# A change to a kernel

A Trainium2 kernel in Tile for eight cores. Each change is traced through the code before it is run; then its result is given, and at the end why.

## The inputs

From the reference program:

~~~python
D_MODEL = 2048
BATCH = 1
SEQ = 512
DEPTH = 1
CHUNK = 64
GDN_HEAD_DIM = 128
GDN_WIDTH = D_MODEL // 2
GDN_HEADS = GDN_WIDTH // GDN_HEAD_DIM
SC_WIDTH = D_MODEL - GDN_WIDTH
GDN_CONV = 4
SC_CONV = 3
FFN_CONV = 3
N_MEM = 256
XATTN_HEADS = 4
XATTN_HEAD_DIM = D_MODEL // XATTN_HEADS
D_FF = ((8 * D_MODEL // 3 + 255) // 256) * 256
N_MIX_IN = 4 * GDN_WIDTH + 2 * GDN_HEADS + 3 * SC_WIDTH
EPS = 1e-6
kernel_name = 'hybrid_gdn_shortconv_memxattn_convffn'
_drawn_inputs = setup_float32
def setup_float32(seed: int = 0) -> dict:
    key = jax.random.key(0)
    ks = jax.random.split(key, 24)
    L, D = DEPTH, D_MODEL
    out_scale = (3 * DEPTH) ** -0.5
    def normal(k, shape, std):
        return jax.random.normal(k, shape, jnp.float32) * std
    def gain(k, shape):
        return 1.0 + normal(k, shape, 0.02)
    dt = jnp.exp(jax.random.uniform(ks[6], (L, GDN_HEADS), jnp.float32,
                                    math.log(1e-3), math.log(1e-1)))
    return {
        'x': normal(ks[0], (BATCH, SEQ, D), 1.0),
        'mem': normal(ks[1], (BATCH, N_MEM, D), 1.0),
        'mix_norm': gain(ks[2], (L, D)),
        'w_mix_in': normal(ks[3], (L, D, N_MIX_IN), D ** -0.5),
        'gdn_conv': normal(ks[4], (L, GDN_CONV, 3 * GDN_WIDTH), GDN_CONV ** -0.5),
        'gdn_a_log': jnp.log(jax.random.uniform(ks[5], (L, GDN_HEADS), jnp.float32, 1.0, 16.0)),
        'gdn_dt_bias': dt + jnp.log(-jnp.expm1(-dt)),
        'gdn_out_norm': gain(ks[7], (L, GDN_HEAD_DIM)),
        'sc_conv': normal(ks[8], (L, SC_CONV, SC_WIDTH), SC_CONV ** -0.5),
        'w_mix_out': normal(ks[9], (L, D, D), D ** -0.5 * out_scale),
        'xattn_norm': gain(ks[10], (L, D)),
        'mem_norm': gain(ks[11], (L, D)),
        'w_xq': normal(ks[12], (L, D, D), D ** -0.5),
        'w_xk': normal(ks[13], (L, D, D), D ** -0.5),
        'w_xv': normal(ks[14], (L, D, D), D ** -0.5),
        'w_xo': normal(ks[15], (L, D, D), D ** -0.5 * out_scale),
        'ffn_norm': gain(ks[16], (L, D)),
        'w_ffn_up': normal(ks[17], (L, D, 2 * D_FF), D ** -0.5),
        'ffn_conv': normal(ks[18], (L, FFN_CONV, 2 * D_FF), FFN_CONV ** -0.5),
        'w_ffn_down': normal(ks[19], (L, D_FF, D), D_FF ** -0.5 * out_scale),
        'final_norm': gain(ks[20], (D,)),
    }
def setup_float32(seed=0):
    import zlib
    import numpy as np
    out = dict(_drawn_inputs(seed))
    spreads = {}
    factors = {'mix_norm': 3.627,
     'gdn_out_norm': 24.706,
     'xattn_norm': 8.0,
     'mem_norm': 8.0,
     'ffn_norm': 21.286,
     'final_norm': 8.252}
    for name, (base, spread) in spreads.items():
        noise = np.random.default_rng([zlib.crc32(name.encode()), seed]).standard_normal(out[name].shape)
        drawn = base * np.exp(spread * noise) if base else spread * noise
        out[name] = __import__('jax').numpy.asarray(drawn.astype(out[name].dtype))
    for name, factor in factors.items():
        out[name] = (out[name] * factor).astype(out[name].dtype)
    return out
def setup_inputs():
    return {k: jnp.asarray(v).astype(jnp.bfloat16) for k, v in setup_float32(0).items()}
~~~

## The kernel

This version passes the check below. Parts that the changes do not touch are left out, as marked.

~~~python
import numpy as np
import ml_dtypes
import concourse.tile as tile
import concourse.bass as bass
from concourse import mybir
AX = ("core_a", "core_b", "hbm")
ALU = mybir.AluOpType
AF = mybir.ActivationFunctionType
BF = mybir.dt.bfloat16
F32 = mybir.dt.float32
I32 = mybir.dt.int32
XYZ = mybir.AxisListType
G8 = [list(range(8))]
NW = 7
NX = 5
EPS = 1e-6
DFF = 5632
def input_shard_spec():
    return {
        "sc_conv": (None, None, AX),
        "w_mix_out": (None, None, AX),
        "xattn_norm": (None, AX),
        "ffn_norm": (None, AX),
        "final_norm": (AX,),
        "w_xk": (None, None, AX),
        "w_xv": (None, None, AX),
        "w_xo": (None, None, AX),
        "w_xq": (None, None, ("core_a", "core_b")),
        "w_ffn_down": (None, None, AX),
        "gdn_a_log": (None, AX),
        "gdn_dt_bias": (None, AX),
    }
def _tables():
    j = np.arange(128)[:, None]
    i = np.arange(128)[None, :]
    mats = [(i == j), (i >= j)]
    for m in range(7):
        b = 1 << m
        mats.append((j // (2 * b) == i // (2 * b)) & (j % (2 * b) < b) & (i % (2 * b) >= b))
    return np.stack([m.astype(np.float32) for m in mats], axis=1)
def kernel(tc, ins, outs):
    with tc.block(schedule_with_timeline_sim=True):
        _body(tc, ins, outs)
def _body(tc, ins, outs):
    nc = tc.nc
    V, S, T, D = nc.vector, nc.scalar, nc.tensor, nc.sync
# ... lines 47 to 51 left out
    pid = D.partition_id()
    vpid = V.partition_id()
    from contextlib import ExitStack, nullcontext
    es = ExitStack()
    sb = es.enter_context(tc.sbuf_pool(name="sb", bufs=1))
    pp = es.enter_context(tc.psum_pool(name="pp", bufs=1))
    def ps_mm(shape=(128, 512), dt=F32, nm="mm"):
        return pp.tile(list(shape), dt, tag="mm", bufs=3, name=nm)
    def ps_g(shape=(128, 512), dt=F32, nm="g"):
        return pp.tile(list(shape), dt, tag="g", bufs=3, name=nm)
    def ps_h(half, shape=(128, 512), dt=F32, nm="h"):
        return pp.tile(list(shape), dt, tag="h%d" % half, bufs=1, name=nm)
    def wt(shape, nm):
        return sb.tile(shape, BF, tag="W", bufs=NW, name=nm)
    nx = [0]
    def exchange(dst, src, rearrange=False):
        nx[0] += 1
        with tc.collective(replica_groups=G8, shared_outs=[dst], sems=1, stream="x%d" % (nx[0] % 4)) as cc:
            if rearrange:
                inc = cc.remote_dma_broadcast_einops(dst, src, remote_sem=cc.sems[0], rearrange="R p S f -> S p R f")
            else:
                inc = cc.remote_dma_broadcast_einops(dst, src, remote_sem=cc.sems[0], repeat="R p f -> S p R f")
            cc.wait_inc(cc.sems[0], inc, acquire=[dst])
    x = ins["x"][0]
    wm = ins["w_mix_in"][0].rearrange("(k p) n -> p k n", p=128)
    xv = x.rearrange("(a p) d -> p a d", p=128)
    xr = []
    wqkv = [wt([128, 8, 3, 128], "wqkv0"), wt([128, 8, 3, 128], "wqkv1")]
    wqs = wm[:, :, 0:3072].rearrange("p k (g c) -> p k g c", g=3)
    tbb = sb.tile([128, 9, 128], BF, name="tbb")
    tbf = sb.tile([128, 2, 128], F32, name="tbf")
    rows = sb.tile([128, 128], BF, name="rows")
    rowc = sb.tile([32, 128], BF, name="rowc")
    V.memset(rows[:], 0.0)
    V.memset(rowc[:], 0.0)
    rowm = sb.tile([32, 128], BF, name="rowm")
    P = nc.gpsimd
    ppid = P.partition_id()
    S.dma_start(out=tbb[:, 0:2, :], in_=tab_bf[:, 0:2, :])
    S.dma_start(out=rowm[0:16, :], in_=ins["mix_norm"][0].rearrange("(r c) -> r c", c=128))
    S.dma_start(out=rowm[16:32, :], in_=ins["mem_norm"][0].rearrange("(r c) -> r c", c=128))
    gcv = ins["gdn_conv"][0].rearrange("t (g c) -> t g c", g=3)
    fcv = ins["ffn_conv"][0]
    P.dma_start(out=tbf[:], in_=tab_f[:, :, :])
    for t4 in range(4):
        P.dma_start(out=rowc[3 * t4:3 * t4 + 3, :], in_=gcv[t4, :, bass.ds(ppid * 128, 128)])
    alog = sb.tile([128, 2], BF, name="alog")
    P.dma_start(out=alog[:, 0:1], in_=ins["gdn_a_log"][:, :].broadcast_to([128, 1]))
    P.dma_start(out=alog[:, 1:2], in_=ins["gdn_dt_bias"][:, :].broadcast_to([128, 1]))
    P.dma_start(out=rowc[12:15, :], in_=ins["sc_conv"][0])
    P.dma_start(out=rowc[15:16, :], in_=ins["gdn_out_norm"][:, :])
    P.dma_start(out=rows[47:49, :], in_=ins["xattn_norm"][0].rearrange("(r c) -> r c", c=128))
    P.dma_start(out=rows[49:51, :], in_=ins["ffn_norm"][0].rearrange("(r c) -> r c", c=128))
    for t3 in range(3):
        for gu in range(2):
            P.dma_start(out=rows[52 + 15 * gu + 5 * t3:57 + 15 * gu + 5 * t3, :],
                        in_=fcv[t3, bass.ds(ppid * 704 + gu * DFF, 640)].rearrange("(i c) -> i c", c=128))
    for gu in range(2):
        P.dma_start(out=rows[82:85, 64 * gu:64 * gu + 64], in_=fcv[:, bass.ds(ppid * 704 + gu * DFF + 640, 64)])
    P.dma_start(out=tbb[:, 2:9, :], in_=tab_bf[:, 2:9, :])
    wab = sb.tile([128, 16, 2, 8], BF, name="wab")
    def ldx(c):
        t = sb.tile([128, 4, 512], BF, tag="X", bufs=NX, name="xr")
        D.dma_start(out=t[:], in_=xv[:, :, c * 512:(c + 1) * 512])
        xr.append(t)
    def ldw(c):
        for k in range(4 * c, 4 * c + 4):
            D.dma_start(out=wqkv[k // 8][:, k % 8], in_=wqs[:, k, :, bass.ds(pid * 128, 128)])
    ldx(0)
    ldw(0)
    ldx(1)
    ldw(1)
    ldx(2)
    ldx(3)
    D.dma_start(out=wab[:].rearrange("p k g h -> p k (g h)"), in_=wm[:, :, 4096:4112])
    ldw(2)
    ldw(3)
    wzs = [wt([128, 8, 4, 128], "wzs0"), wt([128, 8, 4, 128], "wzs1")]
    for k in range(16):
        D.dma_start(out=wzs[k // 8][:, k % 8, 0, :], in_=wm[:, k, bass.ds(3072 + pid * 128, 128)])
    mraw = []
    for a in range(2):
        t = sb.tile([128, 2048], BF, tag="X", bufs=NX, name="mraw")
        D.dma_start(out=t[:], in_=ins["mem"][0, a * 128:(a + 1) * 128, :])
        mraw.append(t)
    def ldp(t, src, n):
        v = src.rearrange("(k p) n -> p k n", p=128)
        for i in range(4):
            D.dma_start(out=t[:, 4 * i:4 * i + 4, :], in_=v[:, 4 * i:4 * i + 4, :])
    wk = wt([128, 16, 256], "wk")
    ldp(wk, ins["w_xk"][0], 256)
    wv = wt([128, 16, 256], "wv")
    ldp(wv, ins["w_xv"][0], 256)
    for k in range(16):
        D.dma_start(out=wzs[k // 8][:, k % 8, 1:4, :],
                    in_=wm[:, k, 4112:7184].rearrange("p (g c) -> p g c", g=3)[:, :, bass.ds(pid * 128, 128)])
    ident = tbb[:, 0, :]
    NEG = tbb[:, 1, :]
    identf = tbf[:, 0, :]
    Uf = tbf[:, 1, :]
    onesb = sb.tile([128, 128], BF, name="onesb")
    onesf = sb.tile([128, 128], F32, name="onesf")
    V.memset(onesb[:], 1.0)
    V.memset(onesf[:], 1.0)
    cc_ = sb.tile([128, 4], F32, name="consts")
    V.memset(cc_[:, 0:1], EPS)
    V.memset(cc_[:, 1:2], 1.0)
    V.memset(cc_[:, 2:3], EPS * 512.0)
    V.memset(cc_[:, 3:4], float(np.log(512.0 ** -0.5)))
    eps_c, one_c, qeps_c, lsc_c = (cc_[:, i:i + 1] for i in range(4))
    col = sb.tile([128, 85], F32, name="col")
    mps = ps_g((128, 32), BF, "mps")
    T.transpose(mps[:], rowm[:], ident[0:32, 0:32])
    V.tensor_copy(col[:, 15:47], mps[:])
    RSH = ALU.logical_shift_right
    def rsq(dst, src, n, scale, eps, add=None, tag="rsq"):
        w = sb.tile([128, 4, 4], F32, tag=tag, bufs=2, name="rsq")
        v, y, t, hv = (w[:, i, 0:n] for i in range(4))
        if add is None:
            V.tensor_scalar(v, src, scale, eps, ALU.mult, ALU.add)
        else:
            V.scalar_tensor_tensor(v, src, scale, add, ALU.mult, ALU.add)
        yi, vi = w[:, 1, 0:n].bitcast(I32), w[:, 0, 0:n].bitcast(I32)
        V.tensor_scalar(yi, vi, 1, None, RSH)
        V.tensor_scalar(hv, v, -0.5, None, ALU.mult)
        V.tensor_scalar(yi, yi, -1, 0x5F3759DF, ALU.mult, ALU.add)
        for it in range(2):
            if n <= 2:
                for i in range(n):
                    V.tensor_scalar(t[:, i:i + 1], y[:, i:i + 1], y[:, i:i + 1], hv[:, i:i + 1], ALU.mult, ALU.mult)
            else:
                V.tensor_tensor(t, y, y, ALU.mult)
                V.tensor_tensor(t, t, hv, ALU.mult)
            V.scalar_tensor_tensor(dst if it == 1 else y, t, 1.5, y, ALU.add, ALU.mult)
        return v
    def after(inst, target):
        tc.add_manual_dep(inst.ins, target.ins.name,
                          mybir.DependencyInfo(mybir.DependencyClass.NoSync, mybir.DependencyReason.DATA),
                          reason="issue order")
        return inst
    def lnrs(dst, srcs, scale, biases, tmp, behind=None):
        o = 0
        for src, b in zip(srcs, biases):
            n = src.shape[-1]
            i_ = S.activation(tmp[:, o:o + n], src, AF.Ln, bias=b, scale=scale)
            if behind is not None:
                after(i_, behind)
            o += n
        return S.activation(dst, tmp[:, 0:o], AF.Exp, scale=-0.5)
    def cl(i):
        return col[:, i:i + 1]
    xT = [sb.tile([128, 8, 516], BF, tag="xT", bufs=2, name="xT%d" % i) for i in range(2)]
    def xTk(k):
        return xT[k // 8][:, k % 8, 0:512]
    ssq = sb.tile([128, 4, 4], F32, name="ssq")
    junk = sb.tile([128, 1024], BF, name="junk")
    V.memset(junk[:], 0.0)
    S.preload_act_table_set("natural_log_exp_and_others")
    wrm = ps_mm(nm="warm")
    for i in range(7):
        T.matmul(wrm[:], onesb[:], junk[:, 0:512], start=True, stop=True)
    ccp = ps_g((128, 32), BF, "ccp")
    bap = ps_h(0, (128, 8), F32, "bap")
    wabo = sb.tile([128, 16, 2], BF, name="wabo")
    def badot(k):
        for a in range(4):
            T.matmul(bap[:, 2 * a:2 * a + 2], xTk(k)[:, a * 128:(a + 1) * 128], wabo[:, k, :],
                     start=(k == 0 and a == 0), stop=(k == 15 and a == 3))
    qkv_ps = [ps_mm(nm="qkv%d" % g) for g in range(3)]
    def transp(c):
        for kk in range(4):
            k = 4 * c + kk
            tp = ps_g((128, 512), BF, "tp")
            for a in range(4):
                T.transpose(tp[:, a * 128:(a + 1) * 128], xr[c][:, a, kk * 128:(kk + 1) * 128], ident)
            if kk % 2 == 0:
                V.tensor_scalar(xTk(k), tp[:], cl(15 + k), None, ALU.mult)
            else:
                S.activation(xTk(k), tp[:], AF.Copy, scale=cl(15 + k))
    def squares(c):
        for a in range(4):
            if a < 2:
                S.activation(junk[:, 0:512], xr[c][:, a, :], AF.Square, accum_out=ssq[:, a, c:c + 1])
            else:
                V.scalar_tensor_tensor(junk[:, 512:1024], xr[c][:, a, :], 1.0, xr[c][:, a, :], ALU.mult, ALU.mult,
                                       accum_out=ssq[:, a, c:c + 1])
    def qkv(c):
        for k in range(4 * c, 4 * c + 4):
            for g in (1, 0, 2):
                T.matmul(qkv_ps[g][:], wqkv[k // 8][:, k % 8, g, :], xTk(k), start=(k == 0), stop=False)
    dgw = sb.tile([128, 15, 128], BF, name="dgw")
    transp(0)
    qkv(0)
    transp(1)
    squares(0)
    qkv(1)
    T.transpose(ccp[:], rowc[:], ident[0:32, 0:32])
    V.tensor_copy(col[:, 0:15], ccp[:, 0:15])
    V.tensor_scalar(col[:, 51:52], ccp[:, 15:16], 0.5, None, ALU.mult)
    for i in (1, 4, 7, 10, 0, 3, 6, 9, 2, 5, 8, 11, 12, 13, 14):
        nc.gpsimd.tensor_scalar(dgw[:, i, :], ident, cl(i), 0.5 if i < 12 else 1.0, ALU.mult, ALU.mult)
    transp(2)
    squares(1)
    squares(2)
    transp(3)
    squares(3)
    V.tensor_copy(wabo[:], wab[:, :, :, bass.ds(vpid, 1)].rearrange("p k g h -> p k (g h)"))
    for k in range(16):
        badot(k)
    for g in (1, 0, 2):
        for k in range(8, 16):
            T.matmul(qkv_ps[g][:], wqkv[k // 8][:, k % 8, g, :], xTk(k), start=False, stop=(k == 15))
    def rowbc(colap, n, nm, mk=ps_g):
        dg = sb.tile([128, n, 128], F32, tag="dgk" if n == 4 else "dg", bufs=1, name="dg_" + nm)
        for i in range(n):
            V.tensor_scalar(dg[:, i, :], identf, colap[:, i:i + 1], None, ALU.mult)
        ps = mk(nm="rb_" + nm)
        T.matmul(ps[:, 0:n * 128], onesf[:], dg[:].rearrange("p n c -> p (n c)"), start=True, stop=True)
        return ps[:, 0:n * 128]
    with tc.high_priority():
        rstd = sb.tile([128, 4], F32, name="rstd")
        V.tensor_reduce(rstd[:], ssq[:], XYZ.X, ALU.add)
        rl = sb.tile([128, 4], F32, name="rl")
        lnrs(rstd[:], [rstd[:]], 1.0 / 2048, [eps_c], rl)
        rb = rowbc(rstd[:], 4, "x")
        rbc = sb.tile([128, 512], F32, name="rbc")
        S.activation(rbc[:], rb, AF.Copy)
    lp = es.enter_context(tc.sbuf_pool(name="mid", bufs=1))
    es_g = ExitStack()
    gp = es_g.enter_context(tc.sbuf_pool(name="gdn", bufs=1))
    def gt(nm, dt=BF, shape=(128, 512), **kw):
        return gp.tile(list(shape), dt, name=nm, **kw)
    def c4(t):
        return t[:].rearrange("p (c i) -> p c i", c=4)
    def bc4(colap):
        return colap.unsqueeze(2).to_broadcast([128, 4, 128])
    hp = tc.high_priority
    with hp():
        sm = sb.tile([128, 72], F32, name="sm")
        def sv(i, n=4):
            return sm[:, i:i + n]
        ba = sm[:, 0:8].rearrange("p (a g) -> p a g", g=2)
        V.tensor_tensor(ba, bap[:].rearrange("p (a g) -> p a g", g=2), rstd[:].unsqueeze(2).to_broadcast([128, 4, 2]), ALU.mult)
        al = sb.tile([128, 2], F32, name="al")
        V.tensor_copy(al[:], alog[:])
        V.tensor_scalar(ba[:, :, 1], ba[:, :, 1], al[:, 1:2], None, ALU.add)
        negA = sb.tile([128, 1], F32, name="negA")
        S.activation(negA[:], al[:, 0:1], AF.Exp)
        sp = sm[:, 8:16].rearrange("p (a g) -> p a g", g=2)
        S.activation(sv(8, 8), sv(0, 8), AF.Abs)
        S.activation(sv(8, 8), sv(8, 8), AF.Exp, scale=-1.0)
        S.activation(sv(8, 8), sv(8, 8), AF.Ln, bias=one_c)
        V.scalar_tensor_tensor(sv(16), ba[:, :, 0], 0.0, sp[:, :, 0], ALU.min, ALU.subtract)
        S.activation(sv(16), sv(16), AF.Exp)
        V.scalar_tensor_tensor(sv(20), ba[:, :, 1], 0.0, sp[:, :, 1], ALU.max, ALU.add)
        V.tensor_scalar(sv(20), sv(20), negA[:, 0:1], -1.0, ALU.mult, ALU.mult)
        beta, gl_ = sv(16), sv(20)
# ... lines 309 to 317 left out
        gbm = ps_g(nm="gbm")
        T.matmul(gbm[:], ident, NEG.unsqueeze(1).to_broadcast([128, 4, 128]), start=True, stop=False)
        T.matmul(gbm[:], onesf[:], Ug[:].rearrange("p c i -> p (c i)"), start=False, stop=True)
        gbp = ps_g(nm="gbp")
# ... lines 322 to 335 left out
    pr_ = sb.tile([128, 516], BF, name="pr")
    with hp():
        for g in (1, 0, 2):
# ... lines 339 to 346 left out
            S.activation(th[:], cp[:], AF.Tanh)
            V.scalar_tensor_tensor(s[:], th[:], 1.0, cp[:], ALU.add, ALU.mult)
            sil[g] = s
        qs, ks, vs = sil
# ... lines 351 to 358 left out
        for c in range(4):
            T.matmul(kkp[:, c * 128:(c + 1) * 128], c4(ks)[:, c, :], c4(ks)[:, c, :], start=True, stop=True)
        V.tensor_scalar(sv(48), nkp[:], EPS, None, ALU.add)
        V.reciprocal(sv(44), sv(48))
        V.tensor_tensor(sv(44), sv(44), beta, ALU.mult)
        s1 = sv(44)
        AT = gt("AT", BF, (128, 4, 128))
        MT = {}
        def level(m, h, eng):
            MT[m, h] = gt("MT%d" % m, BF, (128, 2, 128), tag="MT%d" % m)
            eng.tensor_tensor(MT[m, h][:], AT[:, 2 * h:2 * h + 2, :],
                              tbb[:, 2 + m, :].unsqueeze(1).to_broadcast([128, 2, 128]), ALU.mult)
        for c in range(4):
            V.scalar_tensor_tensor(AT[:, c, :], kkp[:, c * 128:(c + 1) * 128], s1[:, c:c + 1], dTm[:, c, :], ALU.mult, ALU.mult)
        X, Y, tz = [], [], {}
        idb = ident.unsqueeze(1).to_broadcast([128, 2, 128])
        for m in range(1, 7):
            tz[m] = gt("tz%d" % m, BF, (128, 2, 128))
            nc.gpsimd.memset(tz[m][:], 0.0)
        for h in range(2):
            X.append(gt("X%d" % h, BF, (128, 2, 128)))
            Y.append(gt("Y%d" % h, BF, (128, 2, 128)))
        opr = []
        def operands():
# ... lines 383 to 388 left out
            for c in range(4):
                T.transpose(vp[:, c * 128:(c + 1) * 128], c4(vs)[:, c, :], ident)
            vr = gt("vr", BF, (128, 4, 128))
            for c in range(4):
                S.activation(vr[:, c, :], c4(vp)[:, c, :], AF.Copy, scale=irk[:, c:c + 1])
            knp = ps_g((128, 512), BF, "knp")
            for c in range(4):
                T.transpose(knp[:, c * 128:(c + 1) * 128], c4(ks)[:, c, :], ident)
            kg = gt("kg", BF, (128, 4, 128))
            kd = gt("kd", BF, (128, 4, 128))
            for c in range(4):
                S.activation(kg[:, c, :], c4(knp)[:, c, :], AF.Copy, scale=eg[:, c:c + 1])
            V.tensor_tensor(kd[:], c4(knp), bc4(ekd), ALU.mult)
            qkp = ps_g(nm="qkp")
# ... lines 403 to 411 left out
            nq = sv(52)
            V.tensor_scalar(nq, nqp[:], EPS, EPS * 128.0, ALU.add, ALU.mult)
            return vr, kg, kd, atT, qdT, nq, ns1
        def inverse(h):
            level(0, h, V)
            level(1, h, V)
            for m in range(2, 7):
                level(m, h, nc.gpsimd)
            def mk(n, nm, alt=1):
                return ps_g((128, n), F32, nm) if h == 0 else ps_h(alt, (128, n), F32, nm)
            m1 = mk(256, "m1")
            for c in range(2):
                T.matmul(m1[:, c * 128:(c + 1) * 128], MT[0, h][:, c, :], ident, start=True, stop=True)
            V.tensor_tensor(X[h][:], idb, m1[:].rearrange("p (c i) -> p c i", c=2), ALU.subtract)
            V.tensor_tensor(Y[h][:], idb, MT[0, h][:], ALU.subtract)
            for m in range(1, 7):
                b = 1 << m
                if h == 0 and m == 3:
                    opr.append(operands())
                def blk(t, half):
                    return t.rearrange("p c (n t b) -> p (c n) t b", t=2, b=b)[:, :, half, :]
                def blk1(t, half):
                    return t.rearrange("p (n t b) -> p n t b", t=2, b=b)[:, :, half, :]
                def cmp_(ps):
                    return ps.rearrange("p (n b) -> p n b", b=b)
                tp_ = mk(128, "t1")
                for c in range(2):
                    T.matmul(cmp_(tp_[:, c * 64:(c + 1) * 64]), MT[m, h][:, c, :], blk1(X[h][:, c, :], 0), start=True, stop=True)
                t1 = tz[m]
                S.activation(blk(t1[:], 0), cmp_(tp_[:]), AF.Copy, scale=-1.0)
                if m < 6:
                    xp = mk(128, "xp", 0)
                    for c in range(2):
                        T.matmul(cmp_(xp[:, c * 64:(c + 1) * 64]), Y[h][:, c, :], blk1(t1[:, c, :], 0), start=True, stop=True)
                    V.tensor_tensor(blk(X[h][:], 0), cmp_(xp[:]), blk(X[h][:], 0), ALU.add)
                yp = mk(128, "yp")
                for c in range(2):
                    T.matmul(cmp_(yp[:, c * 64:(c + 1) * 64]), t1[:, c, :], blk1(Y[h][:, c, :], 1), start=True, stop=True)
                V.tensor_tensor(blk(Y[h][:], 1), cmp_(yp[:]), blk(Y[h][:], 1), ALU.add)
        inverse(0)
        vr, kg, kd, atT, qdT, nq, ns1 = opr[0]
    inverse(1)
    memT = wt([128, 16, 256], "memT")
    for k4 in range(4):
        tp = ps_mm((128, 4, 256), BF, "mtp")
        for i in range(4):
            k = 4 * k4 + i
            for a in range(2):
                T.transpose(tp[:, i, a * 128:(a + 1) * 128], mraw[a][:, k * 128:(k + 1) * 128], ident)
        for i in range(4):
            k = 4 * k4 + i
            if i % 2:
                V.tensor_scalar(memT[:, k, :], tp[:, i, :], cl(31 + k), None, ALU.mult)
            else:
                S.activation(memT[:, k, :], tp[:, i, :], AF.Copy, scale=cl(31 + k))
    def proj(j):
        ps = ps_mm(nm="pj")
        for k in range(16):
            T.matmul(ps[:], wzs[k // 8][:, k % 8, j, :], xTk(k), start=(k == 0), stop=(k == 15))
        return ps
    zps = proj(0)
    V.tensor_tensor(zt[:], zps[:], rbc[:], ALU.mult)
    thz = gt("thz", F32, tag="f2k", bufs=2)
    tz_ = S.activation(thz[:], zt[:], AF.Tanh, scale=0.5)
    lnset = after(S.preload_act_table_set("natural_log_exp_and_others"), tz_)
    sz = gt("sz")
    V.scalar_tensor_tensor(sz[:], thz[:], 1.0, zt[:], ALU.add, ALU.mult)
    kr = sb.tile([128, 8, 512], BF, tag="KR", bufs=1, name="kr")
    vr2 = sb.tile([128, 8, 512], BF, tag="VR", bufs=1, name="vr2")
    mine = sb.tile([128, 4, 256], BF, tag="dgk", bufs=1, name="minekv")
    for i, w_ in enumerate((wk, wv)):
        for j in range(2):
            ps = ps_mm((128, 256), F32, "kv")
            for k in range(16):
                T.matmul(ps[:], w_[:, k, j * 128:(j + 1) * 128], memT[:, k, :], start=(k == 0), stop=(k == 15))
            S.activation(mine[:, 2 * i + j, :], ps[:], AF.Copy)
        exchange((kr, vr2)[i][:], mine[:, 2 * i:2 * i + 2, :].rearrange("p j s -> p (j s)"))
    msq = sb.tile([128, 4], F32, name="msq")
    mrs = sb.tile([128, 2], F32, name="mrs")
    for a in range(2):
        for e in range(2):
            S.activation(junk[:], mraw[a][:, e * 1024:(e + 1) * 1024], AF.Square, accum_out=msq[:, 2 * a + e:2 * a + e + 1])
    V.tensor_reduce(mrs[:], msq[:].rearrange("p (a e) -> p a e", e=2), XYZ.X, ALU.add)
    lnrs(mrs[:], [mrs[:]], 1.0 / 2048, [eps_c], msq, lnset)
    rbm = sb.tile([128, 256], F32, name="rbm")
    S.activation(rbm[:], rowbc(mrs[:], 2, "m", lambda nm: ps_mm(nm=nm)), AF.Copy)
    kh = sb.tile([128, 2, 512], BF, name="kh")
    V.tensor_tensor(kh[:].rearrange("p r (j m) -> p r j m", j=2),
                    kr[:].rearrange("p (h r) (j m) -> p h r j m", r=2, j=2)[:, bass.ds(vpid // 2, 1)].rearrange("p h r j m -> p (h r) j m"),
                    rbm[:].unsqueeze(1).unsqueeze(1).to_broadcast([128, 2, 2, 256]), ALU.mult)
    V.memset(pr_[:, 0:4], 0.0)
    scr = [None, None]
    def shortconv(h, mk):
        hs = slice(h * 256, h * 256 + 256)
        def proj(j):
            ps = mk((128, 256), F32, "pj")
            for k in range(16):
                T.matmul(ps[:], wzs[k // 8][:, k % 8, j, :], xTk(k)[:, hs], start=(k == 0), stop=(k == 15))
            t = sb.tile([128, 256], BF if j > 1 else F32, tag="sc%d" % j, bufs=1, name="sc%d" % j)
            V.tensor_tensor(t[:], ps[:], rbc[:, hs], ALU.mult)
            return t
        tc_, th_ = proj(2), proj(3)
        V.tensor_tensor(pr_[:, 4 + h * 256:260 + h * 256], tc_[:], th_[:], ALU.mult)
        tb_ = proj(1)
        cv = mk((128, 256), F32, "cv")
        for t3 in range(3):
            T.matmul(cv[:], dgw[:, 12 + t3, :], pr_[:, 2 + t3 + h * 256:258 + t3 + h * 256], start=(t3 == 0), stop=(t3 == 2))
        ysc = sb.tile([128, 256], BF, tag="ysc", bufs=2, name="ysc")
        V.tensor_tensor(ysc[:], tb_[:], cv[:], ALU.mult)
        t = sb.tile([128, 8, 256], BF, tag="SC", bufs=2, name="scr")
        exchange(t[:], ysc[:])
        scr[h] = t
    shortconv(0, ps_mm)
    shortconv(1, ps_mm)
    cps = ps_mm((128, 128), BF, "cps")
    T.transpose(cps[:, 0:85], rows[0:85, :], ident[0:85, 0:85])
    V.tensor_copy(col[:, 47:51], cps[:, 47:51])
    V.tensor_copy(col[:, 52:85], cps[:, 52:85])
    wmo = wt([128, 16, 256], "wmo")
    ldp(wmo, ins["w_mix_out"][0], 256)
    xown = sb.tile([128, 4, 256], BF, name="xown")
    D.dma_start(out=xown[:], in_=xv[:, :, bass.ds(pid * 256, 256)])
    wo = wt([128, 16, 256], "wo")
    ldp(wo, ins["w_xo"][0], 256)
    wq = [wt([128, 8, 512], "wq%d" % i) for i in range(2)]
    for i in range(2):
        for q in range(4):
            D.dma_start(out=wq[i][:, 2 * q:2 * q + 2, :],
                        in_=ins["w_xq"][0].rearrange("(k p) n -> p k n", p=128)[:, 8 * i + 2 * q:8 * i + 2 * q + 2, :])
    ygr = []
    gm = cl(51)
    wT = gt("wT", BF, (128, 4, 128))
    ost = gt("ost", F32, (128, 8))
    st8 = [None, None]
    ops = {}
    def scan(h):
# ... lines 548 to 554 left out
        V.tensor_tensor(ub[:], up_[:].rearrange("p (c i) -> p c i", c=2),
                        s1[:, 2 * h:2 * h + 2].unsqueeze(2).to_broadcast([128, 2, 128]), ALU.mult)
        S.activation(wT[:, 2 * h:2 * h + 2, :], wp_[:].rearrange("p (c i) -> p c i", c=2), AF.Copy)
        for c in (2 * h, 2 * h + 1):
            Sf, Sb = st8
            vn = gt("vn", BF, (128, 128), tag="vn", bufs=2)
            if c == 0:
                V.tensor_copy(vn[:], ub[:, 0, :])
            else:
                pw = ps_g((128, 128), F32, "pw")
                T.matmul(pw[:], wT[:, c, :], Sb[:], start=True, stop=True)
                V.scalar_tensor_tensor(vn[:], pw[:], ns1[:, c:c + 1], ub[:, c % 2, :], ALU.mult, ALU.add)
            if c < 3:
                pS = ps_g((128, 128), F32, "pS")
# ... lines 569 to 571 left out
                if c == 0:
                    V.tensor_copy(Sbn[:], pS[:])
                    S.activation(Sfn[:], pS[:], AF.Copy)
                else:
                    V.scalar_tensor_tensor(Sbn[:], Sf[:], egl[:, c:c + 1], pS[:], ALU.mult, ALU.add)
                    V.scalar_tensor_tensor(Sfn[:], Sf[:], egl[:, c:c + 1], pS[:], ALU.mult, ALU.add)
                st8[:] = Sfn, Sbn
            o_ps = ps_g((128, 128), F32, "o")
# ... lines 580 to 583 left out
    def scanout(h):
        for c in (2 * h, 2 * h + 1):
            so = gt("so", BF, (128, 128), tag="so", bufs=2)
            S.activation(so[:], ops[c][:], AF.Square, accum_out=ost[:, c:c + 1])
        lnrs(ost[:, 4 + 2 * h:6 + 2 * h], [ost[:, 2 * h + c:2 * h + c + 1] for c in range(2)], 1.0 / 128,
             [nq[:, 2 * h + c:2 * h + c + 1] for c in range(2)], gt("lno", F32, (128, 2), tag="lno", bufs=2), lnset)
        yt = ps_g((128, 256), BF, "yt")
        for c in (2 * h, 2 * h + 1):
            on = gt("on", BF, (128, 128), tag="on", bufs=2)
            V.tensor_scalar(on[:], ops[c][:], ost[:, 4 + c:5 + c], None, ALU.mult)
            T.transpose(yt[:, (c % 2) * 128:(c % 2 + 1) * 128], on[:], ident)
        yg = gt("yg", BF, (128, 256), tag="yg", bufs=2)
        V.scalar_tensor_tensor(yg[:], yt[:], gm, sz[:, h * 256:(h + 1) * 256], ALU.mult, ALU.mult)
        yr = sb.tile([128, 8, 256], BF, tag="X", bufs=NX, name="ygr")
        exchange(yr[:], yg[:])
        ygr.append(yr)
    for f, h in ((scan, 0), (scanout, 0), (scan, 1), (scanout, 1)):
        with hp():
            f(h)
    x1f = lp.tile([128, 2, 512], F32, name="x1f")
    x2b = lp.tile([128, 2, 512], BF, name="x2b")
    mo = {}
    def mixsc(h):
        ps = ps_h(h, (128, 2, 256), F32, "mo")
        mo[h] = ps
        for ct in range(2):
            for a in range(2):
                T.matmul(ps[:, ct, a * 128:(a + 1) * 128], xown[:, 2 * h + a, ct * 128:(ct + 1) * 128], ident, start=(ct + a == 0), stop=False)
            for k in range(8):
                T.matmul(ps[:, ct, :], wmo[:, 8 + k, ct * 128:(ct + 1) * 128], scr[h][:, k, :], start=False, stop=False)
# ... lines 614 to 617 left out
    def mixout(h):
        mine = lp.tile([128, 8, 129], F32, tag="big4", bufs=2, name="mx1")
        mb = mine[:].bitcast(BF).rearrange("p s f -> p s f")
        m4 = mb[:, :, 0:256].rearrange("p (hd par) (ct s) -> p hd par ct s", par=2, ct=2)
        sq = lp.tile([128, 2, 256], BF, tag="sq%d" % h, bufs=1, name="sq1")
# ... lines 623 to 626 left out
        par = [mo[h][:, ct, :].rearrange("p (par s) -> p par s", par=2) for ct in range(2)]
        S.activation(m4[:, 3, :, 0, :], par[0], AF.Copy, scale=cl(47))
        V.tensor_scalar(m4[:, 3, :, 1, :], par[1], cl(48), None, ALU.mult)
        S.activation(sq[:], mo[h][:], AF.Square)
        V.tensor_copy(mb[:, 0:6, 0:256].rearrange("p (hd par) f -> p hd par f", par=2),
                      mb[:, 6:8, 0:256].unsqueeze(1).to_broadcast([128, 3, 2, 256]))
        sp_ = (ps_g if h else ps_mm)((128, 2), F32, "sq1p")
        for a in range(2):
            for ct in range(2):
                T.matmul(sp_[:, a:a + 1], sq[:, ct, a * 128:(a + 1) * 128], onesb[:, 0:1], start=(ct == 0), stop=(ct == 1))
        V.tensor_copy(mine[:, :, 128].rearrange("p (hd par) -> p hd par", par=2), sp_[:].unsqueeze(1).to_broadcast([128, 4, 2]))
        rv = sb.tile([128, 8, 129], F32, tag="X", bufs=NX, name="x1r")
        exchange(rv[:], mine[:], rearrange=True)
        x1rv[h] = rv
        V.tensor_copy(x1f[:, :, h * 256:(h + 1) * 256], mo[h][:])
    with hp():
        mixout(0)
    Bm = sb.tile([128, 8, 256], BF, name="Bm")
    def fold(hds):
        for hd in hds:
            for st in range(2):
                ps = ps_mm((128, 256), F32, "bm")
                for kd4 in range(4):
                    r, j = 2 * hd + kd4 // 2, kd4 % 2
                    T.matmul(ps[:], vr2[:, r, j * 256 + st * 128:j * 256 + st * 128 + 128], wo[:, 4 * hd + kd4, :],
                             start=(kd4 == 0), stop=(kd4 == 3))
                S.activation(Bm[:, 2 * hd + st, :], ps[:], AF.Copy, scale=mrs[:, st:st + 1])
    fold((0,))
    with hp():
        mixout(1)
    def attend(h):
        rv = x1rv[h]
        rb_ = rv[:].bitcast(BF).rearrange("p s f -> p s f")
        st = lp.tile([128, 8], F32, tag="st", bufs=2, name="st")
        V.tensor_reduce(st[:, 0:1], rv[:, :, 128], XYZ.X, ALU.add)
        lnrs(st[:, 1:2], [st[:, 0:1]], 0.25, [qeps_c], st[:, 6:7], lnset)
        qp = (ps_g if h else ps_mm)((128, 512), F32, "qp")
        for dt in range(4):
            for k in range(16):
                qlast[h] = T.matmul(qp[:, dt * 128:(dt + 1) * 128], wq[k // 8][:, k % 8, dt * 128:(dt + 1) * 128],
                         rb_[:, k // 2, (k % 2) * 128:(k % 2) * 128 + 128], start=(k == 0), stop=(k == 15))
        qT = lp.tile([128, 4, 128], BF, tag="qT", bufs=2, name="qT")
        S.activation(qT[:], qp[:].rearrange("p (d s) -> p d s", d=4), AF.Copy)
        sp_ = (ps_g if h else ps_mm)((128, 256), F32, "sc")
        for dt in range(4):
            T.matmul(sp_[:], qT[:, dt, :], kh[:, dt // 2, (dt % 2) * 256:(dt % 2) * 256 + 256], start=(dt == 0), stop=(dt == 3))
        V.tensor_reduce(st[:, 2:3], sp_[:], XYZ.X, ALU.max)
        V.tensor_scalar(st[:, 3:4], st[:, 2:3], st[:, 1:2], -1.0, ALU.mult, ALU.mult)
        pe = lp.tile([128, 256], F32, tag="pe", bufs=1, name="pe")
        S.activation(pe[:], sp_[:], AF.Exp, bias=st[:, 3:4], scale=st[:, 1:2], accum_out=st[:, 4:5])
        V.reciprocal(st[:, 5:6], st[:, 4:5])
        pn = lp.tile([128, 256], BF, tag="pn", bufs=2, name="pn")
        V.tensor_scalar(pn[:], pe[:], st[:, 5:6], None, ALU.mult)
        tp = ps_h(h, (128, 256), BF, "ptp")
        for s2 in range(2):
            T.transpose(tp[:, s2 * 128:(s2 + 1) * 128], pn[:, s2 * 128:(s2 + 1) * 128], ident)
        pm = lp.tile([128, 256], BF, tag="pm", bufs=2, name="pm")
        V.tensor_copy(pm[:], tp[:])
        pv = sb.tile([128, 8, 256], BF, tag="X", bufs=NX, name="prv")
        exchange(pv[:], pm[:])
        return pv
    def outproj(h, pv):
        hs = slice(h * 256, (h + 1) * 256)
        mine = lp.tile([128, 258], F32, tag="mx2", bufs=2, name="mx2")
        mb = mine[:].bitcast(BF)
        sq = lp.tile([128, 2, 256], BF, tag="sq%d" % h, bufs=1, name="sq2")
        rv = sb.tile([128, 2064], F32, tag="xT", bufs=2, name="x2r")
        parts = [rv[:, 0:1024].rearrange("p (r f) -> p r f", r=8), rv[:, 1024:2064].rearrange("p (r f) -> p r f", r=8)]
        for ct in range(2):
            ps = (ps_g if h else ps_mm)((128, 256), F32, "pb")
            for e in range(8):
                hd, s2 = e // 2, e % 2
                T.matmul(ps[:], Bm[:, e, ct * 128:(ct + 1) * 128], pv[:, 2 * hd:2 * hd + 2, s2 * 128:(s2 + 1) * 128],
                         start=(e == 0), stop=(e == 7))
            V.tensor_tensor(x2b[:, ct, hs], ps[:], x1f[:, ct, hs], ALU.add)
            V.tensor_scalar(mb[:, ct * 256:(ct + 1) * 256], x2b[:, ct, hs], cl(49 + ct), None, ALU.mult)
            S.activation(sq[:, ct, :], x2b[:, ct, hs], AF.Square)
# ... lines 704 to 741 left out
    def lhs_up(gu, i, k):
        if i < 4:
            return wg[i // 2, gu][:, k, (i % 2) * 128:(i % 2) * 128 + 128]
        if i == 4:
            return wc[k // 8][:, k % 8, 256 * gu:256 * gu + 128]
        return wc[k // 8][:, k % 8, 128:256]
    wfb = fp.tile([128, 256], BF, name="wfb")
    D.dma_start(out=wfb[:], in_=ins["final_norm"][:].unsqueeze(0).broadcast_to([128, 256]))
    halo = fp.tile([128, 11, 2], BF, name="halo")
    V.memset(halo[:], 0.0)
    grv, gmrv = [], []
    for h in range(2):
        rv = x2rv[h]
        rbs = [p_.bitcast(BF) for p_ in rv]
        with hp():
            st = fp.tile([128, 2], F32, tag="st2", bufs=2, name="st2")
            V.tensor_reduce(st[:], rv[1][:, :, 128:130].rearrange("p r a -> p a r"), XYZ.X, ALU.add)
            if h == 0:
                lnrs(st[:], [st[:]], 1.0 / 2048, [eps_c], fp.tile([128, 2], F32, name="st2l"), lnset)
# ... lines 761 to 763 left out
            rf = fp.tile([128, 256], F32, tag="rf", bufs=2, name="rf")
            S.activation(rf[:], rp, AF.Copy)
        gS = [fp.tile([128, 2, 256], BF, tag="gS%d" % i, bufs=1, name="gS%d" % i) for i in range(3)]
        V.memset(gS[2][64:128, 1, :], 0.0)
        if h == 0:
            gR = [sb.tile([128, 8, 512], BF, tag="KR", bufs=1, name="g0r"), sb.tile([128, 8, 512], BF, tag="VR", bufs=1, name="g1r"),
                  fp.tile([128, 8, 512], BF, name="g2r")]
        else:
            gR = [wt([128, 8, 512], "g0r"), fp.tile([128, 8, 512], BF, name="g1r"),
                  sb.tile([128, 8, 512], BF, tag="xT", bufs=2, name="g2r")]
        grv.append(gR)
        def conv_tile(gu, i, row):
# ... lines 776 to 779 left out
            u = fp.tile([128, 258], BF, tag="u", bufs=3, name="u")
# ... lines 781 to 785 left out
            c = fp.tile([128, 256], F32, tag="c", bufs=4, name="c")
# ... lines 787 to 791 left out
        for i in range(5):
            cg = conv_tile(0, i, 52 + i)
            sg = fp.tile([128, 256], BF, tag="sg", bufs=2, name="sg")
# ... lines 795 to 800 left out
        sg = fp.tile([128, 256], BF, tag="sg", bufs=2, name="sgm")
        lsilu = S.activation(sg[0:64, :], cm[0:64, :], AF.Silu)
        mu = fp.tile([128, 256], F32, tag="mu", bufs=1, name="mu")
# ... lines 804 to 806 left out
        gc_ = fp.tile([128, 4, 256], BF, tag="gcomb", bufs=2, name="gcomb")
# ... lines 808 to 813 left out
        D.dma_start(out=wd[r // 3][:, (r % 3) * 5:(r % 3) * 5 + 5, :],
                    in_=wdv[r * 704:r * 704 + 640, :].rearrange("(t p) n -> p t n", p=128))
    for r2 in range(2):
        D.dma_start(out=wd[2][64 * r2:64 * r2 + 64, 10:14, :],
                    in_=wdv.rearrange("(j r q) n -> r q j n", j=4, r=2)[r2, 640:704, :, :])
# ... lines 819 to 822 left out
        ps = ps_mm((128, c1 - c0), F32, nm)
# ... lines 824 to 833 left out
    for a in range(4):
        st = fp.tile([128, 2], F32, tag="st3", bufs=2, name="st3")
        ot = lp.tile([128, 8, 256], BF, tag="big4", bufs=2, name="ot")
        if a < 3:
            ps = down(a, 0, 256, "dn")
            om = fp.tile([128, 129], F32, tag="om", bufs=2, name="om")
            V.tensor_tensor(om[:].bitcast(BF)[:, 0:256], ps[:], wfb[:], ALU.mult)
            S.activation(junk[:, 0:256], ps[:], AF.Square, accum_out=om[:, 128:129])
            rv = sb.tile([128, 8, 129], F32, tag="X", bufs=NX, name="orv")
# ... lines 843 to 850 left out
        om = [fp.tile([128, 64], F32, name="om0"), fp.tile([128, 66], F32, name="om1")]
        rv = [sb.tile([128, 8, 64], F32, tag="X", bufs=NX, name="orv0"), sb.tile([128, 8, 66], F32, tag="X", bufs=NX, name="orv1")]
# ... lines 853 to 867 left out
~~~

## The check

Each version is built for the chip and then run in the instruction-level simulator with its race detector on. The run must end, and the outputs must be finite and agree with the reference within bounds. A version can fail by a data race, a semaphore race, a deadlock, NaN or inf, wrong values, a read of memory that it has not written, or a refusal by the build. The simulator fills memory that was never written with NaN and refuses most reads of bytes that still belong to an earlier tile. Tile gives a tile its slot at its first write; tiles of one tag take their slots in the order in which the code first writes them, while other ready work may be reordered; a deadlock over slots is found when the kernel is built.

## Change 1, to the kernel above

~~~diff
--- before.py
+++ after.py
@@ -22,6 +22,8 @@
         "xattn_norm": (None, AX),
         "ffn_norm": (None, AX),
         "final_norm": (AX,),
+        "mem": (None, None, AX),
+        "mem_norm": (None, AX),
         "w_xk": (None, None, AX),
         "w_xv": (None, None, AX),
         "w_xo": (None, None, AX),
@@ -89,7 +91,7 @@
     ppid = P.partition_id()
     S.dma_start(out=tbb[:, 0:2, :], in_=tab_bf[:, 0:2, :])
     S.dma_start(out=rowm[0:16, :], in_=ins["mix_norm"][0].rearrange("(r c) -> r c", c=128))
-    S.dma_start(out=rowm[16:32, :], in_=ins["mem_norm"][0].rearrange("(r c) -> r c", c=128))
+    S.dma_start(out=rowm[16:18, :], in_=ins["mem_norm"][0].rearrange("(r c) -> r c", c=128))
     gcv = ins["gdn_conv"][0].rearrange("t (g c) -> t g c", g=3)
     fcv = ins["ffn_conv"][0]
     P.dma_start(out=tbf[:], in_=tab_f[:, :, :])
@@ -121,6 +123,8 @@
     ldw(0)
     ldx(1)
     ldw(1)
+    mown = sb.tile([128, 2, 256], BF, tag="X", bufs=NX, name="mown")
+    D.dma_start(out=mown[:], in_=ins["mem"][0].rearrange("(a p) c -> p a c", p=128))
     ldx(2)
     ldx(3)
     D.dma_start(out=wab[:].rearrange("p k g h -> p k (g h)"), in_=wm[:, :, 4096:4112])
@@ -129,11 +133,6 @@
     wzs = [wt([128, 8, 4, 128], "wzs0"), wt([128, 8, 4, 128], "wzs1")]
     for k in range(16):
         D.dma_start(out=wzs[k // 8][:, k % 8, 0, :], in_=wm[:, k, bass.ds(3072 + pid * 128, 128)])
-    mraw = []
-    for a in range(2):
-        t = sb.tile([128, 2048], BF, tag="X", bufs=NX, name="mraw")
-        D.dma_start(out=t[:], in_=ins["mem"][0, a * 128:(a + 1) * 128, :])
-        mraw.append(t)
     def ldp(t, src, n):
         v = src.rearrange("(k p) n -> p k n", p=128)
         for i in range(4):
@@ -161,8 +160,8 @@
     eps_c, one_c, qeps_c, lsc_c = (cc_[:, i:i + 1] for i in range(4))
     col = sb.tile([128, 85], F32, name="col")
     mps = ps_g((128, 32), BF, "mps")
-    T.transpose(mps[:], rowm[:], ident[0:32, 0:32])
-    V.tensor_copy(col[:, 15:47], mps[:])
+    T.transpose(mps[:, 0:18], rowm[0:18, :], ident[0:18, 0:18])
+    V.tensor_copy(col[:, 15:33], mps[:, 0:18])
     RSH = ALU.logical_shift_right
     def rsq(dst, src, n, scale, eps, add=None, tag="rsq"):
         w = sb.tile([128, 4, 4], F32, tag=tag, bufs=2, name="rsq")
@@ -250,6 +249,19 @@
     V.tensor_scalar(col[:, 51:52], ccp[:, 15:16], 0.5, None, ALU.mult)
     for i in (1, 4, 7, 10, 0, 3, 6, 9, 2, 5, 8, 11, 12, 13, 14):
         nc.gpsimd.tensor_scalar(dgw[:, i, :], ident, cl(i), 0.5 if i < 12 else 1.0, ALU.mult, ALU.mult)
+    memT = wt([128, 8, 512], "memT")
+    kmine = sb.tile([128, 258], F32, name="kmine")
+    mT = sb.tile([128, 2, 256], BF, tag="dg", bufs=1, name="mT")
+    mtp = ps_h(1, (128, 2, 256), BF, "mtp")
+    for j in range(2):
+        for a in range(2):
+            T.transpose(mtp[:, j, a * 128:(a + 1) * 128], mown[:, a, j * 128:(j + 1) * 128], ident)
+    for j in range(2):
+        V.tensor_scalar(mT[:, j, :], mtp[:, j, :], cl(31 + j), None, ALU.mult)
+    exchange(memT[:], mT[:].rearrange("p j s -> p (j s)"))
+    for a in range(2):
+        V.scalar_tensor_tensor(junk[:, 512:768], mown[:, a, :], 1.0, mown[:, a, :], ALU.mult, ALU.mult,
+                               accum_out=kmine[:, 256 + a:257 + a])
     transp(2)
     squares(1)
     squares(2)
@@ -451,19 +463,6 @@
         inverse(0)
         vr, kg, kd, atT, qdT, nq, ns1 = opr[0]
     inverse(1)
-    memT = wt([128, 16, 256], "memT")
-    for k4 in range(4):
-        tp = ps_mm((128, 4, 256), BF, "mtp")
-        for i in range(4):
-            k = 4 * k4 + i
-            for a in range(2):
-                T.transpose(tp[:, i, a * 128:(a + 1) * 128], mraw[a][:, k * 128:(k + 1) * 128], ident)
-        for i in range(4):
-            k = 4 * k4 + i
-            if i % 2:
-                V.tensor_scalar(memT[:, k, :], tp[:, i, :], cl(31 + k), None, ALU.mult)
-            else:
-                S.activation(memT[:, k, :], tp[:, i, :], AF.Copy, scale=cl(31 + k))
     def proj(j):
         ps = ps_mm(nm="pj")
         for k in range(16):
@@ -476,28 +475,31 @@
     lnset = after(S.preload_act_table_set("natural_log_exp_and_others"), tz_)
     sz = gt("sz")
     V.scalar_tensor_tensor(sz[:], thz[:], 1.0, zt[:], ALU.add, ALU.mult)
-    kr = sb.tile([128, 8, 512], BF, tag="KR", bufs=1, name="kr")
+    krx = sb.tile([128, 8, 258], F32, tag="KR", bufs=1, name="kr")
+    kr = krx[:].bitcast(BF)[:, :, 0:512]
     vr2 = sb.tile([128, 8, 512], BF, tag="VR", bufs=1, name="vr2")
-    mine = sb.tile([128, 4, 256], BF, tag="dgk", bufs=1, name="minekv")
+    mine = sb.tile([128, 2, 256], BF, tag="dgk", bufs=1, name="minev")
+    kb = kmine[:].bitcast(BF)
     for i, w_ in enumerate((wk, wv)):
         for j in range(2):
             ps = ps_mm((128, 256), F32, "kv")
             for k in range(16):
-                T.matmul(ps[:], w_[:, k, j * 128:(j + 1) * 128], memT[:, k, :], start=(k == 0), stop=(k == 15))
-            S.activation(mine[:, 2 * i + j, :], ps[:], AF.Copy)
-        exchange((kr, vr2)[i][:], mine[:, 2 * i:2 * i + 2, :].rearrange("p j s -> p (j s)"))
-    msq = sb.tile([128, 4], F32, name="msq")
+                T.matmul(ps[:], w_[:, k, j * 128:(j + 1) * 128], memT[:, k // 2, (k % 2) * 256:(k % 2) * 256 + 256],
+                         start=(k == 0), stop=(k == 15))
+            S.activation(mine[:, j, :] if i else kb[:, j * 256:(j + 1) * 256], ps[:], AF.Copy)
+        if i:
+            exchange(vr2[:], mine[:].rearrange("p j s -> p (j s)"))
+        else:
+            exchange(krx[:], kmine[:])
     mrs = sb.tile([128, 2], F32, name="mrs")
-    for a in range(2):
-        for e in range(2):
-            S.activation(junk[:], mraw[a][:, e * 1024:(e + 1) * 1024], AF.Square, accum_out=msq[:, 2 * a + e:2 * a + e + 1])
-    V.tensor_reduce(mrs[:], msq[:].rearrange("p (a e) -> p a e", e=2), XYZ.X, ALU.add)
+    msq = sb.tile([128, 2], F32, name="msq")
+    V.tensor_reduce(mrs[:], krx[:, :, 256:258].rearrange("p r a -> p a r"), XYZ.X, ALU.add)
     lnrs(mrs[:], [mrs[:]], 1.0 / 2048, [eps_c], msq, lnset)
     rbm = sb.tile([128, 256], F32, name="rbm")
     S.activation(rbm[:], rowbc(mrs[:], 2, "m", lambda nm: ps_mm(nm=nm)), AF.Copy)
     kh = sb.tile([128, 2, 512], BF, name="kh")
     V.tensor_tensor(kh[:].rearrange("p r (j m) -> p r j m", j=2),
-                    kr[:].rearrange("p (h r) (j m) -> p h r j m", r=2, j=2)[:, bass.ds(vpid // 2, 1)].rearrange("p h r j m -> p (h r) j m"),
+                    kr.rearrange("p (h r) (j m) -> p h r j m", r=2, j=2)[:, bass.ds(vpid // 2, 1)].rearrange("p h r j m -> p (h r) j m"),
                     rbm[:].unsqueeze(1).unsqueeze(1).to_broadcast([128, 2, 2, 256]), ALU.mult)
     V.memset(pr_[:, 0:4], 0.0)
     scr = [None, None]
~~~

### Trace

1. The diff, hunk by hunk.
 - Shard spec: `mem` and `mem_norm` are split eight ways on their last dimension.
 - `rowm[16:18, :]` replaces `rowm[16:32, :]`.
 - `mown` [128, 2, 256] BF, tag X, is loaded between `ldw(1)` and `ldx(2)`. The two `mraw` tiles go.
 - The `mps` transpose takes 18 rows, and `col[:, 15:33]` is written instead of `col[:, 15:47]`.
 - New block before `transp(2)`: `memT` (tag W, now [128, 8, 512]), `kmine` [128, 258] F32, `mT` (tag dg), `mtp` (PSUM tag h1), one exchange, two squares with `accum_out`.
 - The old `memT` block goes.
 - `krx` [128, 8, 258] F32 in tag KR, with `kr` a bf16 view. `mine` shrinks to [128, 2, 256]. `memT` indices change, `msq` shrinks to [128, 2], and the mean square comes from `krx[:, :, 256:258]`.

2. Shard shapes. `mem` is [1, 256, 2048], so a core holds [1, 256, 256]. `"(a p) c -> p a c"` with p = 128 gives [128, 2, 256], the shape of `mown`. `mem_norm` gives 256 values, and `"(r c) -> r c"` with c = 128 gives two rows, the shape of `rowm[16:18, :]`.
 Does shard index r equal exchange index R? For `w_xk`, sharded by the same `AX`, the code takes exchange slots `(h r)` as heads of two ranks, 512 columns per head. In `attend`, `rb_[:, k // 2, ...]` pairs rank k // 2 with rows k of `w_xq`. Both agree with channels 256R to 256R+255 on rank R.

3. The gain columns. `rowm` has no memset, so rows 18 to 31 stay unwritten. The transpose reads `rowm[0:18, :]` with `ident[0:18, 0:18]`, an 18 by 18 identity as an 18-row contraction needs, and writes `mps[:, 0:18]`. The output is bf16 with an even count of 18, unit step, aligned start. The Trainium skill (PSUM) says a 2-byte transpose writes pairs as words, and that such aligned pairs land at their own addresses.
 Is any of `col[:, 33:47]` still read? `cl(15 + k)` for k = 0..15 reads 15 to 30. `cl(31 + j)` for j = 0, 1 reads 31 and 32. The other printed reads are 0 to 14 and 47 upward. The old reader `cl(31 + k)` up to 46 is in the removed block. No printed line reads the gap.

4. Tag X, five slots. First writes in code order: xr0, xr1, mown, xr2, xr3. That is exactly five, so none waits. Earlier the sixth tile, `mraw` 1, had to wait for an `xr` release. The next X tile is the first `ygr`, which takes a slot of a tile whose readers (`transp`, `squares`) finish without needing `ygr`. The slot size is set by 8·129·4 = 4128 bytes, while `mown` needs 1024.

5. Tag W, seven slots. First writes: wqkv0, wqkv1, wzs0, wzs1, wk, wv from the DMA lines, then memT by the new exchange. memT is the seventh and takes a free slot at once. Size: 8·512·2 = 8192 bytes, equal to 16·256·2. `wmo` is eighth and waits for wqkv0, whose last readers are the `qkv` matmuls; those need nothing from memT. Could the earlier exchange wait for a peer that waits for this one? Each peer needs only its own free seventh slot and its own `mown`, so the slots give no cycle.

6. `mtp` in h1, one buffer. It is 2·256·2 = 1024 bytes, within a bank. Four transposes write [0, 0:128], [0, 128:256], [1, 0:128], [1, 128:256]. Each clears the bits of the bank, but none accumulates, so no partial sum is lost. `bap` is in h0, another bank, and `qkv_ps` are in mm, so the open accumulation groups are untouched. The next printed h1 user is `inverse(1)`, which comes after the two Vector reads. Tile puts the waits between the transposes and those reads, and two live tiles never share a bank.

7. The data in memT. Transposing `mown[:, a, j*128:(j+1)*128]` puts channel j·128+p on the partition and token a·128+s on the free axis. `mT[:, j, :]` holds 256 tokens times the gain `cl(31 + j)`. After the exchange `memT[:, r, j*256 + s]` is channel 256r+128j+p. The K/V matmul at k reads `memT[:, k // 2, (k % 2) * 256 : +256]`: k = 0 is rank 0, j = 0; k = 7 is rank 3, j = 1, channels 896 to 1023; k = 15 is rank 7, j = 1, channels 1920 to 2047. These match rows k·128 of `w_[:, k]`.

8. `mT` in tag dg, one buffer. Size 1024 bytes; `dg_m` with n = 2 is 2·128·4 = 1024. `dg_x` goes to dgk. `mT` is read by the exchange, so `dg_m` waits for the local send. The mean `mrs` feeding `dg_m` depends on the later K exchange, whose matmuls need memT, hence `mT` sent first. The order runs one way.

9. `kmine`. Columns 256 and 257 come from the two `scalar_tensor_tensor` with fp32 `accum_out`. `kb` is 516 bf16 wide, and the two activations write 0:256 and 256:512, which is fp32 columns 0:256. All 258 columns have a writer before `exchange(krx[:], kmine[:])`. The squares read `mown` unscaled, as the old ones read `mraw`. Their dump `junk[:, 512:768]` was set by memset and has the same Vector use as `squares`. Both tensor inputs start at partition 0, so quadrants agree.

10. `krx` and `kr`. The bitcast gives [128, 8, 516], cut to 0:512. The rearrange splits 8 into (h r) and 512 into (j m). After `ds(vpid // 2, 1)` the steps are h 1032, r 516, j 256, m 1, and merging (h r) holds since 1032 = 2·516. Is this operand too deep for the Vector multiply? The partition plus r, j, m is three free dimensions, and j, m are contiguous. The instruction takes three-dimensional patterns by the Trainium skill (DVE scalar operands), and the logical shape is unchanged.

11. The mean square. `"p r a -> p a r"` gives [128, 2, 8], reduced on X to [128, 2]: the sum over eight cores of 256 channels each. The scale 1/2048 fits, and `mrs[:, a]` is token a·128+p as before, so `rowbc` and `fold` (`mrs[:, st:st + 1]`) keep their meaning. `lnrs` writes `msq[:, 0:2]`, its full width.

12. V exchange: `mine[:, j, :]` is written for j = 0 and 1 under i = 1, then flattened to 512, equal to the row of `vr2`. KR is now 8256 bytes against 8192 for `g0r`. Growth is 64 + 1032 bytes less a few; the full total cannot be formed because tiles are in lines left out.

13. Streams. `nx` is one higher for every later exchange, so stream names rotate: memT x1, K x2, V x3, shortconv x0 and x1. Each exchange has its own `sems=1` and waits on its own `cc.sems[0]`. Could the rotation make two waits meet the same increment? Neighbours in one stream are still four apart in code. K in x2 needs memT in x1, which precedes it. The Trainium skill does not say how a stream orders its members; no printed line ties a later exchange ahead of an earlier one in its stream.

14. Removed waits: the old Tensor reads of `mraw` and the 16 gain operations vanish together with their readers; no other printed line names `mraw`. `kr` is now used only in the `kh` line, as `kr.rearrange`.

15. Weighing. Shapes, indices, slots and writers all close on printed lines. The riskiest new access is the bf16 view of `krx` beside its fp32 tail; `kb[:, j * 256:(j + 1) * 256]` and `accum_out=kmine[:, 256 + a:257 + a]` fill it without overlap. What remains open is the SBUF total and the rotation of streams. The forecast is that the version passes.

Verdict before the run: it passes the check (chance of passing: 82 in 100).

### Result

The version passed the check.

## Why change 1 passed

A near version produced NaN or inf:

~~~text
concourse.bass_interp.WorkerFailure: Worker process crashed during simulation: 1 (exit code 1), 2 (exit code 1), 3 (exit code 1), 4 (exit code 1), 5 (exit code 1), 6 (exit code 1), 7 (exit code 1), 8 (exit code 1)
Worker 1 raised bass_rust.NonfiniteError: mps_222 has 1792 nan elements, 43.75%
(The other workers' errors are in this exception's `raised`, and on stderr.)
~~~

From that version to this one:

~~~diff
--- before.py
+++ after.py
@@ -161,6 +161,6 @@
     col = sb.tile([128, 85], F32, name="col")
     mps = ps_g((128, 32), BF, "mps")
-    T.transpose(mps[:], rowm[:], ident[0:32, 0:32])
-    V.tensor_copy(col[:, 15:47], mps[:])
+    T.transpose(mps[:, 0:18], rowm[0:18, :], ident[0:18, 0:18])
+    V.tensor_copy(col[:, 15:33], mps[:, 0:18])
     RSH = ALU.logical_shift_right
     def rsq(dst, src, n, scale, eps, add=None, tag="rsq"):
~~~

The place most easily broken is the gain transpose. `rowm` gets no memset, unlike `rows` and `rowc`. The kernel before the change filled all 32 rows with two DMAs of 16 rows. The change loads only `rowm[16:18, :]`, so rows 18 to 31 are never written.

`T.transpose(mps[:, 0:18], rowm[0:18, :], ident[0:18, 0:18])` reads only the 18 written rows, and `V.tensor_copy(col[:, 15:33], mps[:, 0:18])` copies only those columns. The printed readers, `cl(15 + k)` up to 30 and `cl(31 + j)` up to 32, stay inside them.

The near version kept `T.transpose(mps[:], rowm[:], ident[0:32, 0:32])`. The simulator fills unwritten memory with NaN, so 14 of the 32 columns of `mps` became NaN: 14·128 = 1792 of 4096 elements, 43.75%, exactly the message. The rule comes from the check's description and the message.

The other risk, the index order of the exchanged data, rests on `memT[:, k // 2, (k % 2) * 256:(k % 2) * 256 + 256]`, which meets channel block k. The early reads of memT are ordered by `acquire=[dst]`: this core's later reads of the buffer wait for the announced count, though `wait_inc` itself holds no engine.

On a chip. No chip run of this version is shown, and a pass in the simulator leaves that open.

The trace in hindsight. Step 3 decided it: it noted that rows 18 to 31 stay unwritten and closed this with the 18-row transpose and the readers of `col`. Step 12's "Growth is 64 + 1032 bytes less a few" holds for the printed tiles: `kmine` takes 258·4 = 1032 and KR grows by 64; `minekv` at 2048 bytes shared dgk with the 2048-byte `dg_x`, so that slot keeps its size; `msq` saves 8 bytes, and `mT` equals `dg_m`, so the printed tiles grow by 1088 before padding. Step 14 is right that the 16 old gain operations vanish (the new block has two of its own), but not that they vanish "together with their readers": the K and V matmuls stay and read the new `memT`. Step 15 named the `krx` view as riskiest, whereas the near run points to `rowm`. The pass settles the doubt about space, and the doubt about streams for this simulator run only; step 13 partly rested on no rule about streams.

To carry over. When a change shortens a load into a tile without a memset, check that every later read, a transpose's whole input included, is cut to the rows still written, and that the readers of the result stay inside them.
